# A change to a kernel

A Trainium2 kernel in raw Bass. Each change is traced through the code before it is run; then its result is given, and at the end why.

## The inputs

From the reference program:

~~~python
D_MODEL = 1024
BATCH = 1
SEQ = 2048
DEPTH = 1
MIX_WIDTH = D_MODEL
SSM_WIDTH = MIX_WIDTH // 2
CONV_WIDTH = MIX_WIDTH - SSM_WIDTH
SSM_GROUP = 16
SSM_N_GROUPS = SSM_WIDTH // SSM_GROUP
SSM_STATE = 64
CONV_HEAD_DIM = 64
CONV_N_HEADS = CONV_WIDTH // CONV_HEAD_DIM
CONV_K = 3
DT_MIN = 0.001
DT_MAX = 0.1
EPS = 1e-6
IN_COLS = 2 * SSM_WIDTH + 4 * CONV_WIDTH
GRID_W = 64
CTX_LEN = 256
D_MIX = D_MODEL
F_WIDTH = D_MIX // 4
N_FGROUPS = 4
FGROUP_DIM = F_WIDTH // N_FGROUPS
SSD_WIDTH = D_MIX - F_WIDTH
SSD_HEAD_DIM = 64
SSD_HEADS = SSD_WIDTH // SSD_HEAD_DIM
SSD_GROUPS = 4
HEADS_PER_GROUP = SSD_HEADS // SSD_GROUPS
D_STATE = 128
BC_WIDTH = SSD_GROUPS * D_STATE
CONV_DIM = SSD_WIDTH + 2 * BC_WIDTH
D_CONV = 7
CHUNK = 128
XBC_OFF = F_WIDTH + SSD_WIDTH
IN_WIDTH = XBC_OFF + CONV_DIM + 2 * SSD_HEADS
D_FF = -(-8 * D_MODEL // (3 * 256)) * 256
N_MOD = 6
_drawn_inputs = setup_inputs
def setup_inputs(seed=0):
    out = dict(first_inputs(seed))
    for name, value in second_inputs(seed + 1).items():
        if name != "x":
            out[name + "_2"] = value
    return out
def setup_inputs(seed=0):
    import zlib
    import numpy as np
    out = dict(_drawn_inputs(seed))
    spreads = {}
    factors = {'norm_gain': 2.893,
     'ssm_a_re': 64.0,
     'ssm_a_im': 41.312,
     'ssm_log_dt': 42.488,
     'ssm_b_re': 57.32,
     'ssm_b_im': 58.176,
     'ssm_c_re': 57.928,
     'ssm_c_im': 58.424,
     'ssm_d': 3.008,
     'b_glu': 187.088,
     'ctx_2': 43.432,
     'b_ada_2': 3.463,
     'conv_b_2': 8.0,
     'd_skip_2': 5.24,
     'c_ctx_2': 4.621}
    for name, (base, spread) in spreads.items():
        noise = np.random.default_rng([zlib.crc32(name.encode()), seed]).standard_normal(out[name].shape)
        drawn = base * np.exp(spread * noise) if base else spread * noise
        out[name] = __import__('jax').numpy.asarray(drawn.astype(out[name].dtype))
    for name, factor in factors.items():
        out[name] = (out[name] * factor).astype(out[name].dtype)
    return out
~~~

## The kernel

This version passes the check below. Parts that the changes do not touch are left out, as marked.

~~~python
from contextlib import ExitStack
import math
import numpy as np
import concourse.bass as bass
from concourse import mybir
F32 = mybir.dt.float32
F32R = mybir.dt.float32r
ALU = mybir.AluOpType
ACT = mybir.ActivationFunctionType
P = 128
D = 1024
KD = D // P
L = 2048
LC = 256
LT = L + LC
TILES = L // P
NB = 512
# ... lines 18 to 29 left out
FW = 256
FG = 64
SW = 768
HEADS, HD, SG, ST = 12, 64, 4, 128
HR = HEADS // SG
CONV_DIM = SW + 2 * SG * ST
XT_ = CONV_DIM // P
KC = 7
ROWLEN = 64
XBC = FW + SW
NCH = L // P
CCH = LC // P
FF = 2816
FT = FF // P
class Mem:
    def __init__(self, nc, stage):
        self.nc, self.stage, self.stack, self.sems = nc, stage, ExitStack(), []
    def sb(self, name, *shape):
        return self.stack.enter_context(self.nc.sbuf_tensor(f"{self.stage}_{name}", list(shape), F32))
    def sb_r(self, name, *shape):
        return self.stack.enter_context(self.nc.sbuf_tensor(f"{self.stage}_{name}", list(shape), F32R))
    def ps(self, name, *shape):
        return self.stack.enter_context(self.nc.psum_tensor(f"{self.stage}_{name}", list(shape), F32))
    def sem(self, name):
        self.sems.append(self.nc.alloc_semaphore(f"{self.stage}_{name}"))
        return self.sems[-1]
    def block(self):
        return self.stack.enter_context(self.nc.Block())
# ... lines 58 to 65 left out
def over(ap, shape):
    return ap.broadcast_to(list(shape))
def columns(vec, tiles):
    return vec.rearrange("(k p) -> p k", p=P)
def every_partition(vec, n=P):
    return vec.partition_broadcast(n)
def ahead(eng, n, prepare, finish):
    prepare(0, 0)
    with eng.Fori(0, n // 2 - 1) as i:
        for b in range(2):
            prepare(2 * i + b + 1, 1 - b)
            finish(2 * i + b, b)
    prepare(n - 1, 1)
    finish(n - 2, 0)
    finish(n - 1, 1)
def two_ahead(eng, n, first, second, finish, finish_first=False):
# ... lines 82 to 104 left out
        mm = nc.tensor.matmul(to, left[x], right[y], start=(first and p == 0), stop=(last and p == 2))
# ... lines 106 to 110 left out
        zeroed, made = m.sem("zeroed"), m.sem("made")
        block = m.block()
        @block.gpsimd
        def _(pool):
            nc.gpsimd.memset(ident[:, :], 0.0).then_inc(zeroed, 1)
            nc.gpsimd.memset(ones[:, :], 1.0).then_inc(made, 1)
            pool.wait_ge(zeroed, 1)
            nc.gpsimd.affine_select(out=ident[:, :], in_=ident[:, :], compare_op=ALU.not_equal, fill=1.0,
                                    base=0, pattern=[[-1, P]], channel_multiplier=1).then_inc(made, 1)
            pool.wait_ge(made, 2)
def norm_to_columns(nc, stage, src, tiles, hi, lo, col0, ident, gain, modulation=None):
# ... lines 122 to 132 left out
        ps = [m.ps(f"ps{i}", P, KD, P) for i in range(2)]
        vec = m.sem("vec")
        loaded = [m.sem(f"loaded{i}") for i in range(NX)]
        squared, rooted, inverted, scaled = m.sem("squared"), m.sem("rooted"), m.sem("inverted"), m.sem("scaled")
        turned, placed, shifted = m.sem("turned"), m.sem("placed"), m.sem("shifted")
        his, los = m.sem("his"), m.sem("los")
        ab, eps_set = m.sem("ab"), m.sem("eps_set")
        block = m.block()
        rows = src.rearrange("(t p) d -> t p d", p=P)
# ... lines 142 to 225 left out
        def _(pool):
            if modulation:
                pool.wait_ge(vec, 48)
                with pool.Fori(0, tiles // 2) as i:
                    for j in range(2):
                        t = 2 * i + j
                        pool.wait_ge(placed, t + 3)
                        nc.gpsimd.tensor_tensor(raw[:, j, :, :], raw[:, j, :, :], over(b[:, :, None], (P, KD, P)), ALU.add)\
                          .then_inc(shifted, 1)
        @block.tensor
        def _(pe):
            with pe.Fori(0, tiles // 2) as i:
                for j in range(2):
                    pe.wait_ge(scaled, 2 * i + j + 1)
                    pe.wait_ge(placed, 2 * i + j + 1)
                    for k in range(KD):
                        t = nc.tensor.transpose(ps[j][:, k, :], xn[:, j, k * P:(k + 1) * P], ident[:, :])
                    t.then_inc(turned, 1)
def short_convolution(nc, x_hi, x_lo, w_in, conv_w, out_t):
    with Mem(nc, "sc") as m:
# ... lines 246 to 249 left out
        hs = m.sb("hs", P, L)
        sz = m.sb("sz", P, 2, NB)
        y = m.sb("y", P, L)
        ps = [[m.ps(f"ps{i}{n}", P, NB) for n in range(LB)] for i in range(2)]
        taps_in, v_pad = m.sem("taps_in"), m.sem("v_pad")
        loaded = [m.sem(f"loaded{i}") for i in range(2)]
        (stored, free, his, los, proj, h_out, z_out, c_used, tap, b_used, half_z, z_used) = (m.sem(n) for n in (
            "stored", "free", "his", "los", "proj", "h_out", "z_out", "c_used", "tap", "b_used", "half_z", "z_used"))
        block = m.block()
        TILES_C = CW // P
        PARTS = 4
        H, C, B, Z = range(PARTS)
# ... lines 262 to 278 left out
        def _(sp):
            for k in range(3):
                sp.dma_start(taps[:, k, :], columns(conv_w[k, :], CW // P), allow_slow_non_contiguous=True)\
                  .then_inc(taps_in, 16)
            with sp.Fori(0, TILES_C) as j:
                for part in range(PARTS):
                    sp.wait_ge(los, PARTS * j + part + 1)
                    sp.dma_start(w[:, part % 2, :, :], wv[:, :, PART_AT[part], bass.ds(j * P, P)]).then_inc(loaded[part % 2], 16)
# ... lines 287 to 366 left out
        def _(pool):
            pool.sem_inc(free, 1)
            with pool.Fori(0, TILES_C) as j:
                pool.wait_ge(z_used, LB * j + 2 * LB)
                pool.dma_start(out_t[bass.ds(SSM_W // P + j, 1), :, :].rearrange("k p l -> p (k l)"), y[:, :]).then_inc(stored, 16)
                pool.wait_ge(stored, 16 * j + 16)
                pool.sem_inc(free, 1)
# ... lines 374 to 379 left out
        ps = [m.ps(f"ps{i}", P, NB) for i in range(2)]
        loaded = [m.sem(f"loaded{i}") for i in range(2)]
        stored, free = m.sem("stored"), m.sem("free")
        his, los, proj, gated, done = (m.sem(n) for n in ("his", "los", "proj", "gated", "done"))
        block = m.block()
        wv = w.rearrange("(k p) c -> p k c", p=P)
        @block.sync
        def _(sp):
            with sp.Fori(0, tiles // 2) as i:
                for b in range(2):
                    sp.wait_ge(los, 2 * i + b + 1)
                    sp.dma_start(wt[:, b, :, :], wv[:, :, bass.ds((2 * i + b) * P, P)]).then_inc(loaded[b], 16)
# ... lines 392 to 405 left out
        def _(act):
            nc.scalar.preload_act_table(ACT.Sigmoid)
            def prepare(e, b):
                act.wait_ge(loaded[b], 8 * (e - b) + 16)
                act.wait_ge(proj, (e + 1) * LB)
                nc.scalar.activation(w_hi[:, b, :, :], wt[:, b, :, :], ACT.Copy).then_inc(his, 1)
            def finish(e, b):
                for n in range(LB):
                    t = e * LB + n
                    act.wait_ge(proj, t + 2 * LB + 1)
                    act.wait_ge(done, t + 1)
                    nc.scalar.activation(sg[:, n % 2, :], ps[n % 2][:, :], ACT.Sigmoid).then_inc(gated, 1)
            ahead(act, tiles, prepare, finish)
# ... lines 419 to 422 left out
            def prepare(e, b):
                dve.wait_ge(his, e + 1)
                minus_hi(nc, w_lo[:, b, :, :], wt[:, b, :, :], w_hi[:, b, :, :]).then_inc(los, 1)
            def finish(e, b):
                dve.wait_ge(free, e + 1)
                for n in range(LB):
                    dve.wait_ge(gated, e * LB + n + 1)
                    nc.vector.tensor_tensor(y[:, b, n * NB:(n + 1) * NB], ps[n % 2][:, :], sg[:, n % 2, :], ALU.mult)\
                      .then_inc(done, 1)
# ... lines 432 to 466 left out
        pst = [m.ps(f"pst{i}", P, 4, P) for i in range(4)]
        psk = [m.ps(f"psk{i}", H1, 4, P) for i in range(4)]
        par, bld, cld, dld, chain_, act_done = (m.sem(n) for n in ("par", "bld", "cld", "dld", "chain", "act_done"))
        c_turned, w_turned, k_made, pe_free, w_ready, k_stored, t_loaded, k_pad = (
            m.sem(n) for n in ("c_turned", "w_turned", "k_made", "pe_free", "w_ready", "k_stored", "t_loaded", "k_pad"))
        uc_loaded = m.sem("uc_loaded")
        b_ready, q_ready, k_ready, for_act = (m.sem(n) for n in ("b_ready", "q_ready", "k_ready", "for_act"))
        block = m.block()
        (DT, X, MAG, TH, N, R, SIN, COS, DEN, QR, QI, T) = range(12)
# ... lines 476 to 504 left out
        def _(act):
            act.wait_ge(par, 96)
            nc.scalar.activation(sc[:, DT, :], dt[:, :], ACT.Exp).then_inc(act_done, 1)
            act.wait_ge(for_act, 1)
            nc.scalar.activation(sc[:, MAG, :], sc[:, X, :], ACT.Exp).then_inc(act_done, 1)
            act.wait_ge(for_act, 2)
            nc.scalar.activation(sc[:, SIN, :], sc[:, R, :], ACT.Sin).then_inc(act_done, 1)
            nc.scalar.activation(sc[:, COS, :], sc[:, N, :], ACT.Sin).then_inc(act_done, 1)
        @block.gpsimd
        def _(pool):
            nc.gpsimd.memset(kp[:, :, :], 0.0).then_inc(k_pad, 1)
# ... lines 516 to 518 left out
            def then(ins):
                n[0] += 1
                ins.then_inc(chain_, 1)
                dve.wait_ge(chain_, n[0])
# ... lines 523 to 663 left out
        ps = [m.ps(f"ps{i}", P, NB) for i in range(2)]
        pst = [m.ps(f"pst{i}", P, 4, P) for i in range(2)]
        w_in = [m.sem(f"w_in{i}") for i in range(WR)]
        stored = [m.sem(f"stored{i}") for i in range(2)]
        w_his, w_los, cut, cut_lo, proj, kept, turned, placed = (m.sem(n) for n in (
            "w_his", "w_los", "cut", "cut_lo", "proj", "kept", "turned", "placed"))
        block = m.block()
# ... lines 671 to 746 left out
        ps = [m.ps(f"ps{i}", P, 2, NC8) for i in range(4)]
# ... lines 748 to 751 left out
        made, kept = m.sem("made"), m.sem("kept")
# ... lines 753 to 762 left out
        loaded = [m.sem(f"loaded{i}") for i in range(2)]
        proj, copied, biased, stored = m.sem("proj"), m.sem("copied"), m.sem("biased"), m.sem("stored")
        block = m.block()
# ... lines 766 to 825 left out
        def _(pool):
            pool.wait_ge(gated, 1)
            nc.gpsimd.tensor_tensor(cc[:, :, :], cc[:, :, :], sg[:, :, :], ALU.mult).then_inc(ready, 1)
            recurrence(pool, nc.gpsimd, links[1], slice(QV, QP))
# ... lines 830 to 861 left out
        def _(dve):
            recurrence(dve, nc.vector, links[0], slice(0, QV))
            dve.wait_ge(b_in, 16)
            for part in range(4):
                cols = slice(part * (NM // 4), (part + 1) * (NM // 4))
                dve.wait_ge(copied, (part + 1) * (NM // NB // 4) + 2)
                nc.vector.tensor_tensor(row[:, cols], row[:, cols], bias[:, cols], ALU.add).then_inc(biased, 1)
# ... lines 869 to 871 left out
        ps = [m.ps(f"ps{i}", P, 4, P) for i in range(2)]
        pst = [m.ps(f"pst{i}", P, 4, P) for i in range(2)]
        made, kept, turned, placed = (m.sem(n) for n in ("made", "kept", "turned", "placed"))
        block = m.block()
# ... lines 876 to 914 left out
        def _(dve):
            for half in range(HALF):
                to = yt[:, :, half * P * T8:(half + 1) * P * T8].rearrange("p t (c j) -> p t j c", j=T8)
                for j in range(T8):
                    dve.wait_ge(turned, half * T8 + j + 1)
                    nc.vector.tensor_copy(to[:, :, j, :], pst[j % 2][:, :, :]).then_inc(placed, 1)
def s5_gate(nc, yt, w_glu, b_glu, silu_z, out_t):
    KS = SSM_W // P
# ... lines 923 to 928 left out
        ps = [m.ps(f"ps{i}", P, NB) for i in range(2)]
        loaded, biased = m.sem("loaded"), m.sem("biased")
        z_in = [m.sem(f"z_in{i}") for i in range(2)]
        stored = [m.sem(f"stored{i}") for i in range(2)]
        proj, gated, half_done, done = (m.sem(n) for n in ("proj", "gated", "half_done", "done"))
        block = m.block()
# ... lines 935 to 982 left out
def output_rows_1(nc, y_t, w_out, x, gain, x2):
    with Mem(nc, "or1") as m:
# ... lines 985 to 995 left out
        ps = [m.ps(f"ps{i}", P, D) for i in range(2)]
        g_in, eps_set = m.sem("g_in"), m.sem("eps_set")
# ... lines 998 to 1000 left out
        w_his, w_los, y_his, y_los, proj, added, squared, rooted, inverted, normed, stored, free = (
            m.sem(n) for n in ("w_his", "w_los", "y_his", "y_los", "proj", "added", "squared", "rooted", "inverted", "normed",
                               "stored", "free"))
        block = m.block()
# ... lines 1005 to 1049 left out
            def prepare(t, b):
                act.wait_ge(y_in[b], 8 * (t - b) + 16)
                act.wait_ge(proj, t + 1)
                nc.scalar.activation(y_hi[:, b, :, :], y[:, b, :, :], ACT.Copy).then_inc(y_his, 1)
            def finish(t, b):
                act.wait_ge(added, t + 3)
                nc.scalar.activation(junk[:, :], h[:, b, :], ACT.Square, accum_out=stat[:, b, 0:1]).then_inc(squared, 1)
                act.wait_ge(squared, t + 1)
                nc.scalar.activation(stat[:, b, 1:2], stat[:, b, 0:1], ACT.Sqrt, scale=1.0 / D, bias=eps[:, :])\
                  .then_inc(rooted, 1)
            ahead(act, TILES, prepare, finish)
        @block.vector
        def _(dve):
# ... lines 1063 to 1069 left out
            def prepare(t, b):
                dve.wait_ge(y_his, t + 1)
                nc.vector.tensor_tensor(y_lo[:, b, :, :], y[:, b, :, :], y_hi[:, b, :, :].bitcast(F32), ALU.subtract)\
                  .then_inc(y_los, 1)
# ... lines 1074 to 1094 left out
def convolved_projection(nc, h_hi, h_lo, w, conv_w, conv_b, xbc):
    with Mem(nc, "cp") as m:
# ... lines 1097 to 1100 left out
        rows, half = L // ROWLEN, KC // 2
# ... lines 1102 to 1107 left out
        ps = [m.ps(f"ps{n}", P, NB) for n in range(len(blocks))]
        taps_in, padded = m.sem("taps_in"), m.sem("padded")
        loaded, his, los = m.sem("loaded"), m.sem("his"), m.sem("los")
        proj, kept, tap, silu, stored, free = (m.sem(n) for n in ("proj", "kept", "tap", "silu", "stored", "free"))
        block = m.block()
# ... lines 1113 to 1115 left out
        def _(sp):
            sp.dma_start(taps[:, :, :], conv_w.rearrange("(t p) k -> p t k", p=P)).then_inc(taps_in, 16)
            sp.dma_start(bias[:, :], columns(conv_b, XT_), allow_slow_non_contiguous=True).then_inc(taps_in, 16)
            with sp.Fori(0, XT_) as t:
                sp.wait_ge(los, t + 1)
                sp.dma_start(wt[:, :, :], wv[:, :, bass.ds(t * P, P)]).then_inc(loaded, 16)
# ... lines 1122 to 1134 left out
        def _(act):
# ... lines 1136 to 1139 left out
            def prepare(t, b):
                act.wait_ge(loaded, 16 * t + 16)
                act.wait_ge(proj, (t + 1) * NBL)
                nc.scalar.activation(w_hi[:, b, :, :], wt[:, :, :], ACT.Copy).then_inc(his, 1)
            def finish(t, b):
                act.wait_ge(silu, t + 1)
                for n, (at, size) in enumerate(blocks):
                    act.wait_ge(proj, t * NBL + n + 2 * NBL + 1)
                    if n < LB:
                        r = NB // ROWLEN
                        to = pad[:, b, n * r * pitch:(n + 1) * r * pitch].rearrange("p (r c) -> p r c", c=pitch)
# ... lines 1151 to 1158 left out
        def _(dve):
# ... lines 1160 to 1163 left out
            def prepare(t, b):
                dve.wait_ge(his, t + 1)
                minus_hi(nc, w_lo[:, b, :, :], wt[:, :, :], w_hi[:, b, :, :]).then_inc(los, 1)
# ... lines 1167 to 1192 left out
def decays(nc, h_hi, h_lo, w_dt, dt_bias, a_log, decay_rows, totals, decay_cols, ident, ones):
# ... lines 1194 to 1197 left out
    with Mem(nc, "dec") as m:
# ... lines 1199 to 1204 left out
        rows = m.sb("rows", P, len(groups), P)
        cols = m.sb("cols", P, CH, 3, 64)
        ps = m.ps("ps", P, CH, H2)
# ... lines 1208 to 1211 left out
        pst = m.ps("pst", P, len(groups), P)
        raw_made, raw_kept = m.sem("raw_made"), m.sem("raw_kept")
        blocks = [(n * NB, NB) for n in range(LB)] + [(L, LC)]
        filled, loaded, w_split, proj, for_act, link, exped, ready, summed, turned, stored = (
            m.sem(n) for n in ("filled", "loaded", "w_split", "proj", "for_act", "link", "exped", "ready", "summed", "turned",
                               "stored"))
        block = m.block()
# ... lines 1219 to 1234 left out
        def _(pool):
            nc.gpsimd.memset(tri[:, :, :], 1.0).then_inc(filled, 1)
            nc.gpsimd.memset(cols[:, :, :, :], 0.0).then_inc(filled, 1)
            pool.wait_ge(filled, 2)
            for i, (sign, base) in enumerate(((1, 0), (-1, 0), (-1, -1), (1, -1))):
                nc.gpsimd.affine_select(out=tri[:, i, :], in_=tri[:, i, :], compare_op=ALU.is_ge, fill=0.0, base=base,
                                        pattern=[[sign, P]], channel_multiplier=-sign).then_inc(filled, 1)
        @block.tensor
        def _(pe):
# ... lines 1244 to 1257 left out
            for to, of in ((psa, 0), (psx, 2)):
                for d in range(2):
                    hs = slice(d * HEADS, (d + 1) * HEADS)
# ... lines 1261 to 1267 left out
        def _(act):
            act.wait_ge(loaded, 48)
            nc.scalar.activation(al[:, :], al[:, :], ACT.Exp).then_inc(exped, 1)
            for n, (at, size) in enumerate(blocks):
                act.wait_ge(raw_made, n + 1)
                nc.scalar.activation(raw[:, at:at + size], psr[n % 2][:, 0:size], ACT.Copy).then_inc(raw_kept, 1)
# ... lines 1274 to 1279 left out
        def _(dve):
            n = [0]
            def then(ins):
                n[0] += 1
                ins.then_inc(link, 1)
                dve.wait_ge(link, n[0])
# ... lines 1286 to 1317 left out
            for d in range(2):
                hs, to = slice(d * HEADS, (d + 1) * HEADS), slice(32 * d, 32 * d + HEADS)
                then(nc.vector.tensor_copy(cols[:, :, 0, to], dt_[:, :, hs]))
                then(nc.vector.tensor_copy(cols[:, :, 1, to], a[:, :, hs]))
            dve.wait_ge(turned, 1)
# ... lines 1323 to 1326 left out
            for d in range(2):
                hs, to = slice(d * HEADS, (d + 1) * HEADS), slice(32 * d, 32 * d + HEADS)
                then(nc.vector.tensor_tensor(cols[:, :, 2, to], x[:, :, hs], dt_[:, :, hs], ALU.mult))
            dve.sem_inc(ready, 1)
def turn_chunk(nc, xc, pst, tiles, ident):
    for k in range(tiles):
        t = nc.tensor.transpose(pst[:, k, :], xc[:, k, :], ident[:, :])
    return t
def chunk_states(nc, rows, xw, pss):
    XR = SW // P
    for g in range(SG):
        mm = nc.tensor.matmul(pss[:, g // 2, (g % 2) * HR * HD:(g % 2 + 1) * HR * HD], rows[:, XR + g, :],
                              xw[:, g * HR:(g + 1) * HR, :].rearrange("p h d -> p (h d)"), start=True, stop=True)
# ... lines 1340 to 1408 stand in the diff
        xc = m.sb("xc", P, 2, TS, P)
        dc = m.sb("dc", P, 2, 3 * 64)
        dec = m.sb("dec", P, LT // P, 2 * HEADS)
        rows = m.sb("rows", P, 2, TS, P)
        xw = m.sb("xw", P, 2, HEADS, HD)
        h = m.sb("h", P, 2, HEADS, HD)
        pst = [m.ps(f"pst{i}", P, 12, P) for i in range(2)]
        pss = m.ps("pss", P, 2, NB)
        start, turned, kept, weighted, made, decayed, ahead_s, stored, free, begun = (
            m.sem(n) for n in ("start", "turned", "kept", "weighted", "made", "decayed", "ahead", "stored", "free", "begun"))
        loaded = [m.sem(f"loaded{i}") for i in range(2)]
        block = m.block()
        @block.sync
        def _(sp):
            sp.dma_start(dec[:, :, :].rearrange("p c h -> p (c h)"), every_partition(totals.rearrange("c h -> (c h)")))\
# ... lines 1424 to 1426 left out
            with sp.Fori(0, NCH // 2) as i:
                sp.reg_sub(chunk, chunk, 2)
                last = sp.snap(chunk, min_val=1, max_val=NCH - 1)
                for b in range(2):
                    t = 2 * i + b
                    sp.wait_ge(turned, t + 1)
                    sp.wait_ge(weighted, t + 1)
                    c = last - b
                    sp.dma_start(xc[:, b, :, :], xbc[0:TS, :, bass.ds(c * P, P)].rearrange("k p l -> p k l")).then_inc(loaded[b], 16)
                    sp.dma_start(dc[:, b, :], decay_cols[bass.ds(c, 1), :, :].rearrange("c p x -> p (c x)")).then_inc(loaded[b], 16)
        @block.tensor
        def _(pe):
            pe.sem_inc(turned, 2)
            pe.sem_inc(made, 2)
            def turn(t, b):
                pe.wait_ge(loaded[b], 16 * (t - b) + 32)
                pe.wait_ge(kept, t + 1)
                turn_chunk(nc, xc[:, b, :, :], pst[b], TS, ident).then_inc(turned, 1)
            def states(t, b):
                pe.wait_ge(weighted, t + 3)
                pe.wait_ge(ahead_s, t + 1)
                chunk_states(nc, rows[:, b, :, :], xw[:, b, :, :], pss).then_inc(made, 1)
            ahead(pe, NCH, turn, states)
        @block.scalar
        def _(act):
            act.sem_inc(kept, 2)
            with act.Fori(0, NCH // 2) as i:
                for b in range(2):
                    t = 2 * i + b
                    act.wait_ge(turned, t + 3)
                    act.wait_ge(made, t + 1)
                    nc.scalar.activation(rows[:, b, :, :], pst[b][:, 0:TS, :], ACT.Copy).then_inc(kept, 1)
        @block.vector
        def _(dve):
            dve.sem_inc(weighted, 2)
            dve.sem_inc(ahead_s, 1)
            dve.wait_ge(start, 16)
            nc.vector.tensor_copy(h[:, 0, :, :], hb[:, :, :]).then_inc(begun, 1)
            dve.wait_ge(begun, 1)
            def weigh(t, b):
                dve.wait_ge(kept, t + 3)
                nc.vector.tensor_tensor(xw[:, b, :, :], rows[:, b, 0:XR, :].rearrange("p k (h d) -> p (k h) d", d=HD),
                                        over(dc[:, b, 128 + 32:128 + 32 + HEADS, None], (P, HEADS, HD)), ALU.mult)\
                  .then_inc(weighted, 1)
            def advance(t, b, c):
                dve.wait_ge(free, t + 1)
                nc.vector.tensor_tensor(h[:, 1 - b, :, :], h[:, b, :, :],
                                        over(dec[:, bass.ds(c, 1), HEADS:2 * HEADS].rearrange("p c h -> p (c h)")[:, :, None],
                                             (P, HEADS, HD)), ALU.mult).then_inc(decayed, 1)
# ... lines 1476 to 1508 left out
def ssd_outputs(nc, xbc, silu_z, decay_rows, totals, decay_cols, d_skip, hf, hb_in, y_t, ident, ones):
    XR = SW // P
    TS = XR + SG
    H2 = 2 * HEADS
    IN = 4
    with Mem(nc, "so") as m:
        xc = m.sb("xc", P, IN, XT_, P)
        dc = m.sb("dc", P, IN, 3 * 64)
        decay = m.sb("decay", P, 2, H2, P)
        z = m.sb("z", P, IN, XR, P)
        hb = m.sb("hb", P, IN, HEADS, HD)
        h = m.sb("h", P, 2, HEADS, HD)
        dec = m.sb("dec", P, LT // P, H2)
# ... lines 1522 to 1526 left out
        rows = m.sb("rows", P, 2, TS, P)
        xw = m.sb("xw", P, 2, HEADS, HD)
        xd = m.sb("xd", P, 2, 2, HEADS, HD)
        y = m.sb("y", P, 2, XR, P)
        pst = m.ps("pst", P, 12, P)
        psc = m.ps("psc", P, SG, P)
        psy = m.ps("psy", P, 8, P)
        pss = m.ps("pss", P, 2, NB)
        start, masks, begun = m.sem("start"), m.sem("masks"), m.sem("begun")
        loaded = [m.sem(f"loaded{i}") for i in range(IN)]
        decay_in = [m.sem(f"decay_in{i}") for i in range(2)]
        stored = [m.sem(f"stored{i}") for i in range(2)]
# ... lines 1539 to 1544 left out
        block = m.block()
# ... lines 1546 to 1592 left out
        def _(pe):
            def prepare(c, s, i):
# ... lines 1595 to 1602 left out
            def finish(c, s, i):
# ... lines 1604 to 1613 left out
                for hh in range(HEADS):
                    if hh == 2 * BANK:
                        pe.wait_ge(skipped, c + 1)
                    to = psy[HD * (hh % 2):HD * (hh % 2) + HD, hh // 2, :]
# ... lines 1618 to 1626 left out
        def _(act):
# ... lines 1628 to 1631 left out
            def prepare(c, s, i):
# ... lines 1633 to 1652 left out
        def _(dve):
# ... lines 1654 to 1664 left out
            def prepare(c, s, i):
# ... lines 1666 to 1709 left out
        def _(pool):
# ... lines 1711 to 1717 left out
            def prepare(c, s, i):
# ... lines 1719 to 1732 left out
def fourier_tables():
    B, A8 = L // P, 8
# ... lines 1735 to 1740 left out
    over_c = np.stack([np.concatenate([c, -s], 1), np.concatenate([s, c], 1)], 1)
    k = (B * np.arange(P)[None, :] + np.arange(B)[:, None]).reshape(-1)
    ka = (np.arange(P)[:, None] * k[None, :] % L) * (2 * np.pi / L)
    over_a = np.stack([np.cos(ka), np.sin(ka)], 1)
    return [np.ascontiguousarray(t, np.float32) for t in (over_b, over_c, over_a)]
def fourier_over_b(nc, h_hi, h_lo, w_u, over_b, g_out):
    B, A8 = L // P, 8
    NA = P // A8
    FT2 = FW // P
    with Mem(nc, "fb") as m:
# ... lines 1751 to 1758 left out
        w_in, tb_in, w_split, cut, cut_lo, proj, kept_u, made_g, kept_g, stored, free = (m.sem(n) for n in (
            "w_in", "tb_in", "w_split", "cut", "cut_lo", "proj", "kept_u", "made_g", "kept_g", "stored", "free"))
        block = m.block()
# ... lines 1762 to 1764 left out
        def _(sp):
            sp.dma_start(w[:, :, :], w_u.rearrange("(k p) c -> p k c", p=P)).then_inc(w_in, 16)
            sp.dma_start(tb[:, :], over_b.rearrange("p r c -> p (r c)")).then_inc(tb_in, 16)
        @block.scalar
        def _(act):
            act.sem_inc(cut, 2)
            act.wait_ge(w_in, 16)
            nc.scalar.activation(w_hi[:, :, :], w[:, :, :], ACT.Copy).then_inc(w_split, 1)
# ... lines 1773 to 1779 left out
        def _(dve):
# ... lines 1781 to 1784 left out
            def cut_low(t, b):
                dve.wait_ge(proj, t + 1)
                nc.vector.tensor_copy(s_lo[:, b, :, :].rearrange("p k (b a) -> p k b a", b=B), slab_of(h_lo, t)).then_inc(cut_lo, 1)
# ... lines 1788 to 1816 left out
        def _(pe):
# ... lines 1818 to 1821 left out
            def prepare(t, b):
                pe.wait_ge(cut, t + 3)
                pe.wait_ge(cut_lo, t + 1)
                pe.wait_ge(kept_u, t + 1)
                for k in range(KD):
                    mm = three_products(nc, psu[b][:, :], (s_hi[:, b, k, :], s_lo[:, b, k, :]), (w_hi[:, k, :], w_lo[:, k, :]),
                                        k == 0, k == KD - 1)
                mm.then_inc(proj, 1)
            def finish(t, b):
                pe.wait_ge(kept_u, t + 3)
                pe.wait_ge(kept_g, t + 1)
                for x in range(FT2):
# ... lines 1834 to 1909 stand in the diff
    with Mem(nc, "or2") as m:
        w = m.sb("w", P, WR, D)
        w_hi, w_lo = m.sb_r("w_hi", P, KD, D), m.sb_r("w_lo", P, KD, D)
        gs = m.sb("gs", P, KS)
        gg = m.sb("gg", P, 2, D)
        y = m.sb("y", P, 2, KD, P)
        y_hi, y_lo = m.sb_r("y_hi", P, 2, KD, P), m.sb_r("y_lo", P, 2, KD, P)
        sq = m.sb("sq", P, 2, KS, P)
        ry = m.sb("ry", P, 2, 2, P)
        xr = m.sb("xr", P, 2, D)
# ... lines 1920 to 1923 left out
        ps = [m.ps(f"ps{i}", P, D) for i in range(2)]
# ... lines 1925 to 1933 left out
        block = m.block()
# ... lines 1935 to 1937 left out
        def _(sp):
            def load(t, b):
                sp.wait_ge(y_los, t + 1)
                sp.dma_start(y[:, b, :, :], y_t[:, :, bass.ds(t * P, P)].rearrange("k p l -> p k l")).then_inc(y_in[b], 16)
# ... lines 1942 to 1944 left out
            sp.dma_start(gs[:, :], columns(g_ssd, KS), allow_slow_non_contiguous=True).then_inc(vec_in, 16)
# ... lines 1946 to 1952 left out
            sp.dma_start(gg[:, 0, :], every_partition(g_post)).then_inc(vec_in, 16)
            sp.dma_start(gg[:, 1, :], every_partition(gate)).then_inc(vec_in, 16)
# ... lines 1955 to 1960 left out
        def _(pe):
            pe.sem_inc(proj, 2)
            def first(t, b):
# ... lines 1964 to 1980 left out
        def _(act):
# ... lines 1982 to 1989 left out
            def first(t, b):
# ... lines 1991 to 1999 left out
            def finish(t, b):
                act.wait_ge(proj, t + 3)
                nc.scalar.activation(junk[:, :], ps[b][:, :], ACT.Square, accum_out=stat[:, b, 0:1]).then_inc(squared, 1)
                act.wait_ge(squared, t + 1)
                nc.scalar.activation(stat[:, b, 1:2], stat[:, b, 0:1], ACT.Sqrt, scale=1.0 / D, bias=eps[:, :]).then_inc(rooted, 1)
            two_ahead(act, TILES, first, second, finish)
        @block.vector
        def _(dve):
# ... lines 2008 to 2024 left out
            def prepare(t, b):
# ... lines 2026 to 2054 left out
def feed_forward(nc, x3, g_pre, shift, scale, w_gate, w_up, w_down, g_post, gate, out, ident):
# ... lines 2056 to 2059 left out
    with Mem(nc, "ff") as m:
# ... lines 2061 to 2081 left out
        loaded = [m.sem(f"loaded{i}") for i in range(2)]
        d_in = [m.sem(f"d_in{i}") for i in range(PIECES)]
        xt_in = [m.sem(f"xt_in{i}") for i in range(2)]
        (w_hi, w_lo, proj, gated, made, p_hi, p_lo, used, kept, squared, summed, rooted, inv, normed, added, stored) = (
            m.sem(n) for n in ("w_hi", "w_lo", "proj", "gated", "made", "p_hi", "p_lo", "used", "kept", "squared", "summed",
                               "rooted", "inv", "normed", "added", "stored"))
# ... lines 2088 to 2091 left out
        block = m.block()
# ... lines 2093 to 2196 left out
        def _(act):
# ... lines 2198 to 2220 left out
            def body(n, last):
# ... lines 2222 to 2236 left out
                for j in range(NF):
# ... lines 2238 to 2246 left out
                    if j % FT == FT - 1:
# ... lines 2248 to 2252 left out
                        for r in range(RT):
                            to = nc.scalar.activation(h[:, r, cols], psd[r][:, :], ACT.Copy)
# ... lines 2255 to 2351 left out
        def _(pool):
# ... lines 2353 to 2369 left out
            def body(n, last):
# ... lines 2371 to 2375 left out
                for r in range(RT):
# ... lines 2377 to 2380 left out
                    nc.gpsimd.tensor_tensor(h[:, r, :], h[:, r, :], xr[:, r % 2, :], ALU.add).then_inc(added, 1)
# ... lines 2382 to 2391 left out
def program(nc, d):
    with Mem(nc, "all") as m:
        ident, ones = m.sb("ident", P, P), m.sb("ones", P, P)
        make_constants(nc, ident, ones)
        w_in = d["w_in"][0]
        with Mem(nc, "m1") as m1:
# ... lines 2398 to 2412 left out
            yt = m1.sb("yt", P, SSM_W // P, L)
            s5_outputs(nc, uc, st, q, toeplitz, yt, ident)
            s5_gate(nc, yt, d["w_glu"][0], d["b_glu"][0], d["s_z1"], d["s_y1"])
        output_rows_1(nc, d["s_y1"], d["w_out"][0], d["x"][0], d["final_norm_gain"], d["s_x2"])
        w_in2 = d["w_in_2"][0]
        mod, modc = (lambda i: d["s_mod"][0, i * D:(i + 1) * D]), (lambda i: d["s_mod"][1, i * D:(i + 1) * D])
        with Mem(nc, "m3") as m3:
            h_hi, h_lo = m3.sb_r("h_hi", P, KD, LT), m3.sb_r("h_lo", P, KD, LT)
            gain = d["g_pre_mix_2"][0]
            norm_to_columns(nc, "nc", d["ctx_2"][0], LC // P, h_hi, h_lo, L, ident, gain, (modc(0), modc(1)))
            norm_to_columns(nc, "n2", d["s_x2"], TILES, h_hi, h_lo, 0, ident, gain, (mod(0), mod(1)))
            silu_projection(nc, "z2", h_hi, h_lo, w_in2[:, FW:XBC], SW // P, d["s_z2"])
            convolved_projection(nc, h_hi, h_lo, w_in2[:, XBC:XBC + CONV_DIM], d["conv_w_2"][0], d["conv_b_2"][0], d["s_xbc"])
# ... lines 2426 to 2435 stand in the diff
        output_rows_2(nc, d["s_y2"], d["w_out_2"][0], d["g_ssd_2"][0], d["g_post_mix_2"][0], mod(2), d["s_x2"], d["s_x3"], ones)
        feed_forward(nc, d["s_x3"], d["g_pre_ffn_2"][0], mod(3), mod(4), d["w_gate_2"][0], d["w_up_2"][0], d["w_down_2"][0],
                     d["g_post_ffn_2"][0], mod(5), d["out"][0], ident)
SCRATCH = {
    "s_mod": (2, 6 * D),
    "s_uc": (HALF, P, G1, P), "s_z1": (SSM_W // P, P, L), "s_y1": (KD, P, L), "s_kernels": (H1, G1, 7 * H1 + P), "s_x2": (L, D),
    "s_g": (P // 8, P, FW // P * 2 * P), "s_z2": (SW // P, P, L), "s_xbc": (XT_, P, LT), "s_decay_rows": (LT // P, 2 * HEADS, P), "s_totals": (LT // P, 2 * HEADS),
    "s_decay_cols": (LT // P, P, 3 * 64), "s_hb": (NCH, P, HEADS * HD), "s_y2": (KD, P, L), "s_x3": (L, D),
}
_INS = ["x", "norm_gain", "w_in", "ssm_a_re", "ssm_a_im", "ssm_log_dt", "ssm_b_re", "ssm_b_im", "ssm_c_re", "ssm_c_im",
# ... lines 2446 to 2464 left out
~~~

## The check

Each version is built for the chip and then run in the instruction-level simulator with its race detector on. The run must end, and the outputs must be finite and agree with the reference within bounds. A version can fail by a data race, a semaphore race, a deadlock, NaN or inf, wrong values, a read of memory that it has not written, or a refusal by the build. The simulator fills memory that was never written with NaN and refuses most reads of bytes that still belong to an earlier tile. The race detector takes semaphore waits and drains, with what follows from them, as order. Queue order serves between TensorE's matmuls and transposes, except in the row-tile case below; on another engine it does not order a compute instruction's write after an earlier compute instruction's read, whatever the distance. It also counts as data races, when nothing orders them, two engines on one PSUM bank and 32-partition quadrant, reads included; two matmuls from different row tiles of one tiling mode into one bank and quadrant; and two Pool instructions in which different Q7 cores both read or both write the same 16 partitions, the cores being counted from each operand's start partition. A wait on an engine's compute instruction covers its earlier compute instructions. Most reads of SBUF or PSUM bytes last written under another tensor's name are refused, padding included.

## Change 1, to the kernel above

~~~diff
--- before.py
+++ after.py
@@ -1340,69 +1340,69 @@
     return mm
 def states_view(h):
     return h.rearrange("p (b x) d -> p b (x d)", b=2)
-def context_states(nc, xbc, totals, decay_cols, hf, hb, ident):
+def context_states(nc, m, block, xbc, totals, decay_cols, hf, hb, ident):
     XR, TS = SW // P, SW // P + SG
-    with Mem(nc, "cst") as m:
-        xc = m.sb("xc", P, CCH, TS, P)
-        dc = m.sb("dc", P, CCH, 3, 64)
-        dec = m.sb("dec", P, LT // P, 2 * HEADS)
-        rows = m.sb("rows", P, TS, P)
-        xw = m.sb("xw", P, HEADS, HD)
-        pst = m.ps("pst", P, 12, P)
-        pss = m.ps("pss", P, 2, NB)
-        loaded, turned, kept, weighted, made, link = (m.sem(n) for n in ("loaded", "turned", "kept", "weighted", "made", "link"))
-        block = m.block()
-        work = [(0, 0, hf, True), (0, 1, hb, True), (1, 0, hf, False), (1, 1, hb, False)]
-        @block.sync
-        def _(sp):
-            for c in range(CCH):
-                sp.dma_start(xc[:, c, :, :], xbc[0:TS, :, L + c * P:L + (c + 1) * P].rearrange("k p l -> p k l")).then_inc(loaded, 16)
-                sp.dma_start(dc[:, c, :, :].rearrange("p a b -> p (a b)"), decay_cols[NCH + c, :, :]).then_inc(loaded, 16)
-            sp.dma_start(dec[:, :, :].rearrange("p c h -> p (c h)"), every_partition(totals.rearrange("c h -> (c h)")))\
-              .then_inc(loaded, 16)
-        @block.tensor
-        def _(pe):
-            pe.wait_ge(loaded, 80)
-            for c in range(CCH):
-                if c:
-                    pe.wait_ge(kept, c)
-                turn_chunk(nc, xc[:, c, :, :], pst, TS, ident).then_inc(turned, 1)
-                for x in range(2):
-                    pe.wait_ge(weighted, 2 * c + x + 1)
-                    chunk_states(nc, rows, xw, pss).then_inc(made, 1)
-        @block.scalar
-        def _(act):
-            for c in range(CCH):
-                act.wait_ge(turned, c + 1)
-                if c:
-                    act.wait_ge(made, 2 * c)
-                nc.scalar.activation(rows[:, :, :], pst[:, 0:TS, :], ACT.Copy).then_inc(kept, 1)
-        @block.vector
-        def _(dve):
-            n = [0]
-            def then(ins):
-                n[0] += 1
-                ins.then_inc(link, 1)
-                dve.wait_ge(link, n[0])
-            dve.wait_ge(loaded, 80)
-            for w, (c, x, h, first) in enumerate(work):
-                dve.wait_ge(kept, c + 1)
-                if w:
-                    dve.wait_ge(made, w)
-                nc.vector.tensor_tensor(xw[:, :, :], rows[:, 0:XR, :].rearrange("p k (h d) -> p (k h) d", d=HD),
-                                        over(dc[:, c, 2, 32 * x:32 * x + HEADS, None], (P, HEADS, HD)), ALU.mult).then_inc(weighted, 1)
-                dve.wait_ge(made, w + 1)
-                sts = pss[:, :, 0:2 * HR * HD]
-                if first:
-                    then(nc.vector.tensor_copy(states_view(h), sts))
-                elif x == 0:
-                    then(nc.vector.tensor_tensor(h, h, over(dec[:, NCH + 1, 0:HEADS, None], (P, HEADS, HD)), ALU.mult))
-                    then(nc.vector.tensor_tensor(states_view(h), states_view(h), sts, ALU.add))
-                else:
-                    t = xw[:, :, :]
-                    then(nc.vector.tensor_copy(states_view(t), sts))
-                    then(nc.vector.tensor_tensor(t, t, over(dec[:, NCH, HEADS:2 * HEADS, None], (P, HEADS, HD)), ALU.mult))
-                    then(nc.vector.tensor_tensor(h, h, t, ALU.add))
+    xc = m.sb("c_xc", P, CCH, TS, P)
+    dc = m.sb("c_dc", P, CCH, 3, 64)
+    dec = m.sb("c_dec", P, LT // P, 2 * HEADS)
+    rows = m.sb("c_rows", P, TS, P)
+    xw = m.sb("c_xw", P, HEADS, HD)
+    pst = m.ps("c_pst", P, 12, P)
+    pss = pst[:, 0:8, :].rearrange("p (b x) q -> p b (x q)", b=2)
+    taken = m.sem("c_taken")
+    loaded, turned, kept, weighted, made, link = (m.sem(n) for n in ("c_loaded", "c_turned", "c_kept", "c_weighted", "c_made", "c_link"))
+    work = [(0, 0, hf, True), (0, 1, hb, True), (1, 0, hf, False), (1, 1, hb, False)]
+    @block.sync
+    def _(sp):
+        for c in range(CCH):
+            sp.dma_start(xc[:, c, :, :], xbc[0:TS, :, L + c * P:L + (c + 1) * P].rearrange("k p l -> p k l")).then_inc(loaded, 16)
+            sp.dma_start(dc[:, c, :, :].rearrange("p a b -> p (a b)"), decay_cols[NCH + c, :, :]).then_inc(loaded, 16)
+        sp.dma_start(dec[:, :, :].rearrange("p c h -> p (c h)"), every_partition(totals.rearrange("c h -> (c h)")))\
+          .then_inc(loaded, 16)
+    @block.tensor
+    def _(pe):
+        pe.wait_ge(loaded, 80)
+        for c in range(CCH):
+            if c:
+                pe.wait_ge(taken, 2 * c)
+            turn_chunk(nc, xc[:, c, :, :], pst, TS, ident).then_inc(turned, 1)
+            for x in range(2):
+                pe.wait_ge(weighted, 2 * c + x + 1)
+                chunk_states(nc, rows, xw, pss).then_inc(made, 1)
+    @block.scalar
+    def _(act):
+        for c in range(CCH):
+            act.wait_ge(turned, c + 1)
+            if c:
+                act.wait_ge(made, 2 * c)
+            nc.scalar.activation(rows[:, :, :], pst[:, 0:TS, :], ACT.Copy).then_inc(kept, 1)
+    @block.vector
+    def _(dve):
+        n = [0]
+        def then(ins):
+            n[0] += 1
+            ins.then_inc(link, 1)
+            dve.wait_ge(link, n[0])
+        dve.wait_ge(loaded, 80)
+        for w, (c, x, h, first) in enumerate(work):
+            dve.wait_ge(kept, c + 1)
+            if w:
+                dve.wait_ge(made, w)
+            nc.vector.tensor_tensor(xw[:, :, :], rows[:, 0:XR, :].rearrange("p k (h d) -> p (k h) d", d=HD),
+                                    over(dc[:, c, 2, 32 * x:32 * x + HEADS, None], (P, HEADS, HD)), ALU.mult).then_inc(weighted, 1)
+            dve.wait_ge(made, w + 1)
+            sts = pss[:, :, 0:2 * HR * HD]
+            if first:
+                then(nc.vector.tensor_copy(states_view(h), sts))
+            elif x == 0:
+                then(nc.vector.tensor_tensor(h, h, over(dec[:, NCH + 1, 0:HEADS, None], (P, HEADS, HD)), ALU.mult))
+                then(nc.vector.tensor_tensor(states_view(h), states_view(h), sts, ALU.add))
+            else:
+                t = xw[:, :, :]
+                then(nc.vector.tensor_copy(states_view(t), sts))
+                then(nc.vector.tensor_tensor(t, t, over(dec[:, NCH, HEADS:2 * HEADS, None], (P, HEADS, HD)), ALU.mult))
+                then(nc.vector.tensor_tensor(h, h, t, ALU.add))
+            dve.sem_inc(taken, 1)
 def backward_states(nc, xbc, totals, decay_cols, hb, hb_in, ident):
     XR, TS = SW // P, SW // P + SG
     with Mem(nc, "bst") as m:
@@ -1834,76 +1834,74 @@
                     mm = nc.tensor.matmul(psg[b][:, x, :], u[:, b, x * P:(x + 1) * P], tb[:, :], start=True, stop=True)
                 mm.then_inc(made_g, 1)
             ahead(pe, NA, prepare, finish)
-def fourier_rest(nc, g_in, over_c, over_a, y_t):
+def fourier_rest(nc, m, block, g_in, over_c, over_a, y_t):
     B, A8 = L // P, 8
     NA = P // A8
     FT2 = FW // P
     SCALE = 1.0 / math.sqrt(L * FG)
-    with Mem(nc, "fr") as m:
-        tc = m.sb("tc", P, 2, 2 * P)
-        ta = m.sb("ta", P, 2, L)
-        g = m.sb("g", P, NA, FT2 * 2, B, A8)
-        gs = m.sb("gs", P, 2, FT2 * 2, P)
-        hs = m.sb("hs", P, 2, FT2, 2, P)
-        y = m.sb("y", P, FT2, L)
-        psh = [m.ps(f"psh{i}", P, FT2, 2 * P) for i in range(2)]
-        psy = [m.ps(f"psy{i}", P, FT2, P) for i in range(2)]
-        (loaded, g_loaded, cut_g, made_h, kept_h, made_y, kept_y, stored) = (m.sem(n) for n in (
-            "loaded", "g_loaded", "cut_g", "made_h", "kept_h", "made_y", "kept_y", "stored"))
-        block = m.block()
-        @block.sync
-        def _(sp):
-            for t in range(0, NA, 4):
-                sp.dma_start(g[:, t:t + 4, :, :, :].rearrange("p t x k a -> p t (x k a)"), g_in[t:t + 4, :, :].rearrange("t p x -> p t x"))\
-                  .then_inc(g_loaded, 16)
-            sp.dma_start(tc[:, :, :], over_c).then_inc(loaded, 16)
-            sp.dma_start(ta[:, :, :], over_a).then_inc(loaded, 16)
-            sp.wait_ge(kept_y, B + 2)
-            for k in range(FT2):
-                sp.dma_start(y_t[k, :, :], y[:, k, :]).then_inc(stored, 16)
-            sp.wait_ge(stored, 16 * FT2)
-        @block.scalar
-        def _(act):
-            act.wait_ge(g_loaded, NA // 4 * 16)
-            with act.Fori(0, B // 2) as i:
-                for b in range(2):
-                    t = 2 * i + b
-                    act.wait_ge(made_h, t + 1)
-                    nc.scalar.activation(gs[:, b, :, :].rearrange("p x (t a) -> p x t a", a=A8),
-                                         g[:, :, :, bass.ds(t, 1), :].rearrange("p t x k a -> p x t (k a)"), ACT.Copy).then_inc(cut_g, 1)
-        @block.vector
-        def _(dve):
-            dve.sem_inc(kept_h, 2)
-            dve.sem_inc(kept_y, 2)
-            dve.sem_inc(made_y, 1)
-            def prepare(t, b):
-                dve.wait_ge(made_h, t + 3)
-                nc.vector.tensor_copy(hs[:, b, :, :, :].rearrange("p t r c -> p t (r c)"), psh[b][:, :, :]).then_inc(kept_h, 1)
-            def finish(t, b):
-                dve.wait_ge(made_y, t + 2)
-                to = y[:, :, :].rearrange("p t (k1 k2) -> p t k1 k2", k2=B)[:, :, :, bass.ds(t, 1)].rearrange("p t a b -> p t (a b)")
-                nc.vector.tensor_scalar(to, psy[b][:, :, :], SCALE, None, ALU.mult).then_inc(kept_y, 1)
-            ahead(dve, B, prepare, finish)
-        @block.tensor
-        def _(pe):
-            pe.sem_inc(made_h, 2)
-            pe.wait_ge(loaded, 32)
-            def prepare(t, b):
-                pe.wait_ge(cut_g, t + 1)
-                pe.wait_ge(kept_h, t + 1)
-                for x in range(FT2):
-                    for ri in range(2):
-                        mm = nc.tensor.matmul(psh[b][:, x, :], gs[:, b, 2 * x + ri, :], tc[:, ri, :], start=(ri == 0), stop=(ri == 1))
-                mm.then_inc(made_h, 1)
-            def finish(t, b):
-                pe.wait_ge(kept_h, t + 3)
-                pe.wait_ge(kept_y, t + 1)
-                for x in range(FT2):
-                    for ri in range(2):
-                        mm = nc.tensor.matmul(psy[b][:, x, :], hs[:, b, x, ri, :], ta[:, ri, bass.ds(t * P, P)],
-                                              start=(ri == 0), stop=(ri == 1))
-                mm.then_inc(made_y, 1)
-            ahead(pe, B, prepare, finish)
+    tc = m.sb("tc", P, 2, 2 * P)
+    ta = m.sb("ta", P, 2, L)
+    g = m.sb("g", P, NA, FT2 * 2, B, A8)
+    gs = m.sb("gs", P, 2, FT2 * 2, P)
+    hs = m.sb("hs", P, 2, FT2, 2, P)
+    y = m.sb("y", P, FT2, L)
+    psh = [m.ps(f"psh{i}", P, FT2, 2 * P) for i in range(2)]
+    psy = [m.ps(f"psy{i}", P, FT2, P) for i in range(2)]
+    (loaded, g_loaded, cut_g, made_h, kept_h, made_y, kept_y, stored) = (m.sem(n) for n in (
+        "loaded", "g_loaded", "cut_g", "made_h", "kept_h", "made_y", "kept_y", "stored"))
+    @block.sync
+    def _(sp):
+        for t in range(0, NA, 4):
+            sp.dma_start(g[:, t:t + 4, :, :, :].rearrange("p t x k a -> p t (x k a)"), g_in[t:t + 4, :, :].rearrange("t p x -> p t x"))\
+              .then_inc(g_loaded, 16)
+        sp.dma_start(tc[:, :, :], over_c).then_inc(loaded, 16)
+        sp.dma_start(ta[:, :, :], over_a).then_inc(loaded, 16)
+        sp.wait_ge(kept_y, B + 2)
+        for k in range(FT2):
+            sp.dma_start(y_t[k, :, :], y[:, k, :]).then_inc(stored, 16)
+        sp.wait_ge(stored, 16 * FT2)
+    @block.scalar
+    def _(act):
+        act.wait_ge(g_loaded, NA // 4 * 16)
+        with act.Fori(0, B // 2) as i:
+            for b in range(2):
+                t = 2 * i + b
+                act.wait_ge(made_h, t + 1)
+                nc.scalar.activation(gs[:, b, :, :].rearrange("p x (t a) -> p x t a", a=A8),
+                                     g[:, :, :, bass.ds(t, 1), :].rearrange("p t x k a -> p x t (k a)"), ACT.Copy).then_inc(cut_g, 1)
+    @block.vector
+    def _(dve):
+        dve.sem_inc(kept_h, 2)
+        dve.sem_inc(kept_y, 2)
+        dve.sem_inc(made_y, 1)
+        def prepare(t, b):
+            dve.wait_ge(made_h, t + 3)
+            nc.vector.tensor_copy(hs[:, b, :, :, :].rearrange("p t r c -> p t (r c)"), psh[b][:, :, :]).then_inc(kept_h, 1)
+        def finish(t, b):
+            dve.wait_ge(made_y, t + 2)
+            to = y[:, :, :].rearrange("p t (k1 k2) -> p t k1 k2", k2=B)[:, :, :, bass.ds(t, 1)].rearrange("p t a b -> p t (a b)")
+            nc.vector.tensor_scalar(to, psy[b][:, :, :], SCALE, None, ALU.mult).then_inc(kept_y, 1)
+        ahead(dve, B, prepare, finish)
+    @block.tensor
+    def _(pe):
+        pe.sem_inc(made_h, 2)
+        pe.wait_ge(loaded, 32)
+        def prepare(t, b):
+            pe.wait_ge(cut_g, t + 1)
+            pe.wait_ge(kept_h, t + 1)
+            for x in range(FT2):
+                for ri in range(2):
+                    mm = nc.tensor.matmul(psh[b][:, x, :], gs[:, b, 2 * x + ri, :], tc[:, ri, :], start=(ri == 0), stop=(ri == 1))
+            mm.then_inc(made_h, 1)
+        def finish(t, b):
+            pe.wait_ge(kept_h, t + 3)
+            pe.wait_ge(kept_y, t + 1)
+            for x in range(FT2):
+                for ri in range(2):
+                    mm = nc.tensor.matmul(psy[b][:, x, :], hs[:, b, x, ri, :], ta[:, ri, bass.ds(t * P, P)],
+                                          start=(ri == 0), stop=(ri == 1))
+            mm.then_inc(made_y, 1)
+        ahead(pe, B, prepare, finish)
 def output_rows_2(nc, y_t, w_out, g_ssd, g_post, gate, x2, x3, ones):
     KF = FW // P
     KS = SW // P
@@ -2426,10 +2424,12 @@
             decays(nc, h_hi, h_lo, w_in2[:, XBC + CONV_DIM:], d["dt_bias_2"][0], d["a_log_2"][0], d["s_decay_rows"],
                    d["s_totals"], d["s_decay_cols"], ident, ones)
             fourier_over_b(nc, h_hi, h_lo, w_in2[:, 0:FW], d["t_over_b"], d["s_g"])
-        fourier_rest(nc, d["s_g"], d["t_over_c"], d["t_over_a"], d["s_y2"])
         with Mem(nc, "m4") as m4:
             hf, hb = m4.sb("hf", P, HEADS, HD), m4.sb("hb", P, HEADS, HD)
-            context_states(nc, d["s_xbc"], d["s_totals"], d["s_decay_cols"], hf[:, :, :], hb[:, :, :], ident)
+            with Mem(nc, "cf") as m5:
+                block = m5.block()
+                context_states(nc, m5, block, d["s_xbc"], d["s_totals"], d["s_decay_cols"], hf[:, :, :], hb[:, :, :], ident)
+                fourier_rest(nc, m5, block, d["s_g"], d["t_over_c"], d["t_over_a"], d["s_y2"])
             backward_states(nc, d["s_xbc"], d["s_totals"], d["s_decay_cols"], hb, d["s_hb"], ident)
             ssd_outputs(nc, d["s_xbc"], d["s_z2"], d["s_decay_rows"], d["s_totals"], d["s_decay_cols"], d["d_skip_2"][0],
                         hf, d["s_hb"], d["s_y2"], ident, ones)
~~~

### Trace

1. The diff, hunk by hunk.
 - `context_states` takes `m` and `block` from its caller. Its SBUF tensors and semaphores gain the prefix `c_`. The separate `pss` (2 banks) becomes a view of `pst`. A semaphore `taken` is added: DVE increments it after each work item, and PE waits `taken, 2 * c` where it waited `kept, c`.
 - `fourier_rest` takes `m` and `block` too; its body is only dedented, and keeps `psh`, `psy` and eight semaphores.
 - `program` drops the early `fourier_rest` call. Inside `m4` it opens `Mem(nc, "cf")`, makes one block, and calls `context_states` and then `fourier_rest` on it.

2. The new view. `pst` is (128, 12, 128) fp32, which is 6144 bytes or three 2 KiB banks. `pst[:, 0:8, :].rearrange("p (b x) q -> p b (x q)", b=2)` gives x = 4 and shape (128, 2, 512), with strides that merge. Index b = 0 is bank 0 and b = 1 is bank 1. `chunk_states` writes `pss[:, g // 2, (g % 2) * 192 : ...]`, so columns 0..383 of each bank; no output crosses a bank. DVE reads `pss[:, :, 0:2 * HR * HD]`, the same 384 columns. Both views are of one tensor, so no byte changes its name. Each group is a single `start=True, stop=True` matmul, so clearing the written bits of the bank for the next group destroys no open sum: the Trainium skill's PSUM page says that only bits are cleared, not data.

3. Can the first matmul overwrite transposes that ACT has not read? For c = 0, PE makes tiles 0..9 (banks 0, 1 and half of 2) and increments `turned` to 1. ACT waits for that, copies `pst[:, 0:TS, :]` to `rows`, and `kept` becomes 1. PE next waits `weighted, 1`. DVE makes that increment with the `xw` multiply, which follows `dve.wait_ge(kept, c + 1)`. So ACT's read completes before `weighted` reaches 1 and before the matmuls. It closes transitively.

4. Does the second set of matmuls overwrite the first before DVE has read it? For w = 0, DVE waits `made, 1` and runs `then(nc.vector.tensor_copy(states_view(h), sts))`, which waits on `link` 1. Then `taken` becomes 1. For w = 1, DVE waits `made, 1`, weighs, and `weighted` becomes 2; PE was waiting for 2. The read of `sts` completed before that multiply was issued. It is ordered, and the single pair of banks is enough.

5. Does the second chunk's transpose overwrite the w = 1 result? PE at c = 1 waits `taken, 2`. DVE reaches 2 after w = 1: it waits `made, 2`, copies `sts` into `hb`, waits for the copy on `link`, then executes `dve.sem_inc(taken, 1)`. A sequencer increment is not a completion signal for earlier work by itself (the PSUM page warns of this), but here the `link` wait stands between the copy and the increment, so the copy is finished. The replaced `kept` wait is implied too: `taken` at 2 rests on DVE having seen `kept` 1.

6. Collisions at c = 1, reads included. ACT waits `turned, 2`, which follows `taken` 2, so DVE's read of w = 1 is over when ACT reads the same banks. ACT also waits `made, 2` before replacing `rows`, which covers the matmuls that read it; the DVE multiplies that read it produced `weighted` 1 and 2, which PE awaited. PE's matmuls for w = 2 wait `weighted, 3`, which follows `kept` 2, ACT's second read. At w = 2 DVE waits `made, 3`, scales `h`, then adds `sts`, each chained. For w = 3, `weighted` 4 comes after that add. At its end DVE waits `made, 4` and reads `sts`; nothing rewrites `pst` again. There is no same-bank pair left unordered.

7. Is there a cycle from the new wait? PE at c = 1 needs w = 0 and w = 1 of DVE, which need `kept` 1, `made` 1 and 2, all issued by PE and ACT before that point. Only w = 2 needs `kept` 2. The order turned 1, kept 1, weighted 1, made 1, taken 1, weighted 2, made 2, taken 2, turned 2, kept 2, weighted 3 runs through. The increments of `taken` all come from DVE, in order; the wait for 2 has one possible set.

8. The merged block: can one stage block the other? On each engine the context body comes first in program text. SP has no wait in it: four chunk loads and one totals load give `loaded` 5 × 16 = 80, matching `wait_ge(loaded, 80)`. SP then issues the four `g` loads (64 = `NA // 4 * 16`) and two table loads (32). ACT, DVE and PE finish the context work before their Fourier work, whose first increments (`made_h` 2, `kept_h` 2, `kept_y` 2, `made_y` 1) merely come later. The context waits name only `c_` semaphores, so there is no cross dependency backwards.

9. The Fourier loop, re-run with late starts. At t = 0, ACT waits `made_h` 1, satisfied by PE's 2, and cuts `gs`; PE waits `cut_g` 1 and `kept_h` 1, and `made_h` becomes 3; DVE waits 3. At a middle t = 7, ACT waits 8, meaning six real products, so slot 1's t = 5 product is finished before `gs` slot 1 is rewritten. The last `finish(15, 1)` brings `kept_y` to 18 = B + 2, which SP awaits before the stores. The counts balance.

10. PSUM overlap between the stages. PE cannot write `psh[0]` while DVE still reads `sts`: it waits `kept_h` 1, which DVE raises only after its context work. `pst` takes exactly three whole banks, the two `psh` tensors are 2 KiB each, and the two `psy` tensors 1 KiB each. Placed one after another, `pst` shares no bank with `psh`, and starting at three whole banks keeps the later relative bank boundaries. The total is at most seven banks, even with each `psy` padded to a bank.

11. SBUF and names. The context tensors take about 21 KiB and the Fourier ones 74 KiB, plus `hf`, `hb` and the constants: about 102 KiB of the roughly 208 KiB. Names are distinct through `c_`. Every new tensor has its writer: DMA for `c_xc`, `c_dc`, `c_dec`, ACT for `c_rows`, DVE for `c_xw`; `hf` and `hb` are first written by the copies at w = 0 and 1.

12. DRAM order. `fourier_rest` reads `s_g`, made in `m3`, which has closed; the context reads `s_xbc`, `s_totals` and `s_decay_cols`, also from `m3`. The Fourier stage writes tiles of `s_y2` that the context never touches, and waits `stored` 32. `backward_states` follows the closed `m5`.

13. Does the changed nesting do harm? The block is now entered before the tensors, so the tensors are released first and the block closes after. Addresses are fixed while building, and nothing else is allocated between. Two bodies are registered for each of sync, tensor, scalar and vector on one block; the code of `Block`, and Mem's exit (within the omitted lines 58 to 65), are not printed. No printed line shows a refusal, and the remaining doubt lies here.

14. Weighing. The riskiest new access is the transpose of chunk 1 into banks whose w = 1 states DVE reads; `pe.wait_ge(taken, 2 * c)` after DVE's `link` wait closes it. No fault was found in data order, values, counts or space. The forecast is a pass, the remaining risk being the double registration on one block.

Verdict before the run: it passes the check (chance of passing: 87 in 100).

### Result

The version passed the check.

## Why change 1 passed

A near version failed with a data race:

~~~text
PsumBankConflict: PSUM bank conflict (core 0): DVE READ(cf_psy) and the earlier PE WRITE(cf_psy) both use PSUM bank 7, partitions 0-31, and nothing orders them: the earlier instruction is PE instruction #6864 and engine DVE is only synchronized with PE instructions through #6859.
Prior Instruction I-7822 :  PE Matmult out=[dt.float32@cf_psy_set+256:[[512, 128], [1, 128]]] in=[dt.float32@cf_ta_set:R[PE_tmp_7820][[4096, 128], [1, 128]], dt.float32@cf_hs_set+512:[[1024, 128], [1, 128]]] start_tensor_calc=True stop_tensor_calc=False tile_size=(128, 128) tile_position=(0, 0) 
[cut]
~~~

From that version to this one:

~~~diff
--- before.py
+++ after.py
@@ -1349,5 +1349,6 @@
     xw = m.sb("c_xw", P, HEADS, HD)
     pst = m.ps("c_pst", P, 12, P)
-    pss = m.ps("c_pss", P, 2, NB)
+    pss = pst[:, 0:8, :].rearrange("p (b x) q -> p b (x q)", b=2)
+    taken = m.sem("c_taken")
     loaded, turned, kept, weighted, made, link = (m.sem(n) for n in ("c_loaded", "c_turned", "c_kept", "c_weighted", "c_made", "c_link"))
     work = [(0, 0, hf, True), (0, 1, hb, True), (1, 0, hf, False), (1, 1, hb, False)]
@@ -1364,5 +1365,5 @@
         for c in range(CCH):
             if c:
-                pe.wait_ge(kept, c)
+                pe.wait_ge(taken, 2 * c)
             turn_chunk(nc, xc[:, c, :, :], pst, TS, ident).then_inc(turned, 1)
             for x in range(2):
@@ -1402,4 +1403,5 @@
                 then(nc.vector.tensor_tensor(t, t, over(dec[:, NCH, HEADS:2 * HEADS, None], (P, HEADS, HD)), ALU.mult))
                 then(nc.vector.tensor_tensor(h, h, t, ALU.add))
+            dve.sem_inc(taken, 1)
 def backward_states(nc, xbc, totals, decay_cols, hb, hb_in, ident):
     XR, TS = SW // P, SW // P + SG
@@ -1845,5 +1847,5 @@
     y = m.sb("y", P, FT2, L)
     psh = [m.ps(f"psh{i}", P, FT2, 2 * P) for i in range(2)]
-    psy = m.ps("psy", P, 2, FT2, P)
+    psy = [m.ps(f"psy{i}", P, FT2, P) for i in range(2)]
     (loaded, g_loaded, cut_g, made_h, kept_h, made_y, kept_y, stored) = (m.sem(n) for n in (
         "loaded", "g_loaded", "cut_g", "made_h", "kept_h", "made_y", "kept_y", "stored"))
@@ -1879,5 +1881,5 @@
             dve.wait_ge(made_y, t + 2)
             to = y[:, :, :].rearrange("p t (k1 k2) -> p t k1 k2", k2=B)[:, :, :, bass.ds(t, 1)].rearrange("p t a b -> p t (a b)")
-            nc.vector.tensor_scalar(to, psy[:, b, :, :], SCALE, None, ALU.mult).then_inc(kept_y, 1)
+            nc.vector.tensor_scalar(to, psy[b][:, :, :], SCALE, None, ALU.mult).then_inc(kept_y, 1)
         ahead(dve, B, prepare, finish)
     @block.tensor
@@ -1897,5 +1899,5 @@
             for x in range(FT2):
                 for ri in range(2):
-                    mm = nc.tensor.matmul(psy[:, b, x, :], hs[:, b, x, ri, :], ta[:, ri, bass.ds(t * P, P)],
+                    mm = nc.tensor.matmul(psy[b][:, x, :], hs[:, b, x, ri, :], ta[:, ri, bass.ds(t * P, P)],
                                           start=(ri == 0), stop=(ri == 1))
             mm.then_inc(made_y, 1)
~~~

The place most easily broken is the pair of Fourier output slots. PE's `finish(t, b)` waits `pe.wait_ge(kept_y, t + 1)`. With `kept_y` starting at 2, this covers only DVE's read of t-2, so PE may write one slot while DVE reads the other. That is safe only if the slots lie in different PSUM banks.

The near version held both in `psy = m.ps("psy", P, 2, FT2, P)`: 2 × 2 × 128 × 4 = 2048 bytes, one bank. The message's PE write at `cf_psy_set+256` is slot b = 1. The DVE read was likely slot 0, since its operand is cut. Both fall in bank 7, partitions 0-31, and DVE is synchronized with PE only through #6859, while the write is #6864.

This version, like the kernel before the change, uses `psy = [m.ps(f"psy{i}", P, FT2, P) for i in range(2)]`; the pass implies separate banks. In the shared frame, a separate two-bank `pss` would raise the total to 3 + 2 + 2 + 2 = 9 banks. Making `pss` a view of `pst` leaves seven, and `pe.wait_ge(taken, 2 * c)` orders that reuse.

The deciding rule is the check's and message's bank rule. The Trainium skill's PSUM page also states it: two engines at once on one bank and quadrant collide, even at disjoint columns. No chip run is shown.

The trace in hindsight. The forecast was right. One remark is false but harmless: step 7 says that only w = 2 needs `kept` 2, while w = 3 waits `dve.wait_ge(kept, c + 1)` with c = 1 too; the order it gives still runs through. Steps 3 to 6 decided the reuse of `pst`: their `kept`, `weighted`, `made`, `link` and `taken` chains hold on recount. Step 10's seven banks also recount.

Step 10 compared the two stages but never asked whether `psy0` and `psy1` share a bank, the risk that the near run exposed; "even with each `psy` padded to a bank" left both placements open. Step 9 balanced counts without testing a PE write against a DVE read of the other slot.

Step 13 rested on left-out lines 58 to 65 and an unseen `Block`. The pass settles that doubt: two bodies per engine on one block are accepted.

To carry over. When two PSUM-using stages are merged under one allocation frame, add up the banks and check that double-buffered slots which PE writes while DVE reads still sit in separate banks. Where banks are reused to make room, follow the waits from the last read to the next write.
